# A change to a kernel

A Trainium2 kernel in raw Bass. Each change is traced through the code before it is run; then its result is given, and at the end why.

## The inputs

From the reference program:

~~~python
D_MODEL = 1024
BATCH = 1
SEQ = 256
DEPTH = 2
N_EVEN = (DEPTH + 1) // 2
N_ODD = DEPTH // 2
NORM_EPS = 1e-6
SSD_HEAD_DIM = 64
SSD_HEADS = 16
SSD_GROUPS = 2
SSD_HEADS_PER_GROUP = SSD_HEADS // SSD_GROUPS
SSD_STATE = 128
SSD_CHUNK = 128
CONV_WIDTH = 4
D_SSM = SSD_HEADS * SSD_HEAD_DIM
CONV_DIM = D_SSM + 2 * SSD_GROUPS * SSD_STATE
GLA_HEADS = 4
GLA_KEY_DIM = D_MODEL // 2
GLA_VAL_DIM = D_MODEL
GLA_HEAD_K = GLA_KEY_DIM // GLA_HEADS
GLA_HEAD_V = GLA_VAL_DIM // GLA_HEADS
GLA_GATE_RANK = 16
GLA_GATE_NORM = 16.0
GLA_CHUNK = 64
IN_SIZES = (D_SSM, CONV_DIM, SSD_HEADS, GLA_KEY_DIM, GLA_KEY_DIM, GLA_VAL_DIM, GLA_VAL_DIM, GLA_GATE_RANK)
IN_COLS = sum(IN_SIZES)
MIX_WIDTH = D_SSM + GLA_VAL_DIM
MLA_HEADS = 16
MLA_NOPE = 64
MLA_ROPE = 32
MLA_V = 64
MLA_Q_RANK = 384
MLA_KV_RANK = 256
ROPE_THETA = 10000.0
ATTN_BLOCK = 128
FFN_HIDDEN = -(-(8 * D_MODEL) // (3 * 256)) * 256
N_RET_HEADS = 4
RET_HEAD_DIM = 128
RET_WIDTH = N_RET_HEADS * RET_HEAD_DIM
def setup_inputs(seed=0):
    out = dict(first_inputs(seed))
    for name, value in second_inputs(seed + 1).items():
        if name != "x":
            out[name + "_2"] = value
    return out
def setup_inputs(seed=0):
    import zlib
    import numpy as np
    out = dict(_drawn_inputs(seed))
    spreads = {}
    factors = {'ssd_norm': 3.811,
     'gla_gk_b': 2.731,
     'gla_norm': 6.016,
     'mix_norm_odd': 8.0,
     'q_lora_norm': 8.0,
     'kv_lora_norm': 8.0,
     'q_nope_norm': 8.0,
     'q_rope_norm': 8.0,
     'k_nope_norm': 8.0,
     'k_rope_norm': 8.0,
     'ffn_norm': 2.72,
     'ret_norm_g_2': 31.237,
     'pool_scale_2': 22.693,
     'conv_b_pw1_2': 31.591,
     'conv_b_dw_2': 46.308,
     'conv_ln_g_2': 108.736,
     'conv_ln_b_2': 200.0,
     'conv_b_pw2_2': 200.0,
     'mixer_norm_g_2': 2.877,
     'ffn_norm_g_2': 8.0}
    for name, (base, spread) in spreads.items():
        noise = np.random.default_rng([zlib.crc32(name.encode()), seed]).standard_normal(out[name].shape)
        drawn = base * np.exp(spread * noise) if base else spread * noise
        out[name] = jnp.asarray(drawn.astype(out[name].dtype))
    for name, factor in factors.items():
        out[name] = (out[name] * factor).astype(out[name].dtype)
    return out
~~~

## The kernel

This version passes the check below. Parts that the changes do not touch are left out, as marked.

~~~python
from contextlib import ExitStack
import numpy as np
import concourse.bass as bass
from concourse import mybir
F32 = mybir.dt.float32
F32R = mybir.dt.float32r
I32 = mybir.dt.int32
U32 = mybir.dt.uint32
ALU = mybir.AluOpType
ACT = mybir.ActivationFunctionType
AX = mybir.AxisListType.X
P = 128
# ... lines 13 to 64 left out
def chunk_numbers():
    seen, out = {}, {}
    for n, part in enumerate(PLAN):
        i = seen.get(part[0], 0)
# ... lines 69 to 83 left out
class Tally:
# ... lines 85 to 91 left out
    def sig(self, key, *names, by=1):
        n = self.count.get(key, 0) + by
# ... lines 94 to 98 left out
    def at(self, name):
        return self.value.get(name, (None, 0))
# ... lines 101 to 108 left out
class Ring:
    def __init__(self, spots):
        self.over = tuple(range(8))
        self.turn = 0
        self.tenant = {}
        self.kept = set()
        self.spots = spots
    def take(self, name, bank=None, keep=False):
        if bank is None:
            while self.over[self.turn % len(self.over)] in self.kept:
                self.turn += 1
            bank = self.over[self.turn % len(self.over)]
            self.turn += 1
        gone = self.tenant.get(bank)
        self.tenant[bank] = name + ".gone"
        self.spots[name] = bank
        if keep:
            self.kept.add(bank)
        return bank, gone
class Room:
    def __init__(self, arena):
        self.arena, self.at = arena, 0
    def __call__(self, n, *shape):
        a = self.arena[:, self.at:self.at + n]
        self.at += n
        assert self.at <= self.arena.shape[1], self.at
        return cut(a, *shape) if shape else a
def cut(ap, a, b=None):
    if b is None:
        return ap.rearrange("p (a b) -> p a b", a=a)
    return ap.rearrange("p (a b c) -> p a b c", a=a, b=b)
def bc(ap, shape, axis):
    return ap.unsqueeze(axis).to_broadcast(shape)
def f32(ap):
    return ap.bitcast(F32)
class SsdTiles:
    def __init__(self, arena):
        room = Room(arena)
        self.xbc = room(12 * 259, 12)
        self.xs = room(2048, 2)
        self.bt = room(256, 2)
        self.zs, self.gs, self.v = room(2048, 2), room(2048, 2), room(2048, 2)
        self.q, self.k, self.X, self.U = (room(1024) for _ in range(4))
        self.kend = room(1024, 2)
        self.S = room(1536, 2, 3)
        self.sT = room(1024)
        self.xdte = room(1024)
        self.M = room(1536, 3)
        self.pv = room(1024, 2)
        self.cb4 = room(128)
        self.glT = room(256)
        small = room(32 * 14)
        self.w2 = room(512)
        a = 12 * 259 + 2304 + 2048
        self.acc = cut(arena[:, a:a + 3072], 12)
        self.xdt = cut(arena[:, 0:2048], 2)
        (self.dtr, self.nabs, self.u, self.w1, self.lw, self.dm, self.e0, self.dt, self.a, self.ea, self.acol,
         self.eac, self.dec) = [small[:, 32 * i:32 * i + 32] for i in range(13)]
class FfnTiles:
    def __init__(self, arena):
        self.gr, self.ur = arena[:, 0:512], arena[:, 512:1024]
        self.sg = cut(arena[:, 1024:2048], 2)
        self.hh = cut(arena[:, 2048:3072], 2)
        self.dg, self.rb = arena[:, 3072:3328], arena[:, 3328:3584]
        self.rb2 = bc(self.rb, [P, 2, 256], 1)
class MlaTiles:
    def __init__(self, arena):
        room = Room(arena)
        self.c1 = room(NC1)
        self.cq = room(1344, 2)
        self.qt = room(3072, 2, 16)
        self.kf = room(3072, 2, 16)
        self.v = room(2048, 2)
        self.o = room(2048, 2)
        self.qT = room(4096, 16)
        self.kT = room(4096, 16)
        self.Sb = [room(512) for _ in range(3)]
        self.PT = [room(512) for _ in range(2)]
        self.sqb = [room(512) for _ in range(2)]
        self.stats = room(32 * 4)
        self.kr = room(64, 2)
        self.tabs = [room(32, 2) for _ in range(8)]
# ... lines 191 to 198 stand in the diff
        self.c2 = room(NC2)
        room(2048)
        self.q, self.k, self.v, self.g, self.u, self.tq, self.tk = (room(1024, 2) for _ in range(7))
        self.qT, self.kT = room(1024, 4), room(1024, 4)
        self.Ms = room(1024, 2)
        self.kd, self.sta = room(512), room(512)
        self.tmp = room(512)
        self.pw = room(512)
        self.yT = room(1024, 4)
        self.cs, self.sn = room(128, 2), room(128, 2)
        self.ang, self.kk = room(128), room(128)
        self.ps = room(4)
        self.bst = room(48)
        self.mv = room(16)
        self.pi = self.ps[:, 0:2].bitcast(I32)
    def cst(self, name):
        a, n = C2[name]
        return self.c2[:, a:a + n]
ON_PE = (7, 8, 8, 8, 8, 9, 13, 18)
ON_POOL = (7, 8, 7, 8, 7, 8, 7, 3)
ON_DVE = tuple(30 - a - b for a, b in zip(ON_PE, ON_POOL))
FIRST = (10, 7, 7, 7, 7, 7, 6, 15)
DIAG0 = tuple(sum(ON_PE[:i]) for i in range(8))
NX = 12
AHEAD = 1
class ConfTiles:
    def __init__(self, arena):
        room = Room(arena)
        self.rows = room(1024)
        self.up = room(8 * 286, 8)
        self.cv = room(2048, 8)
        self.dn = room(2048, 2)
        self.sg = room(512, 2)
        self.bst = room(24)
        self.mv = room(4)
        self.part = room(256 * 3, 3)
        self.prod = room(256 * NX, NX)
        self.diag = room(2048 * len(DIAG_LOADS), 16 * len(DIAG_LOADS))
SSD_UNITS = [(c, g, hh) for c in range(2) for g in range(2) for hh in range(2)]
MLA_BLOCKS = [("q", 0, 16, 32, 64), ("q", 0, 8, 64, 0), ("q", 8, 8, 64, 0), ("k", 0, 8, 64, 0), ("k", 8, 8, 64, 0),
              ("v", 0, 8, 64, 0), ("v", 8, 8, 64, 0)]
MLA_ROUNDS = [x for h in range(0, 16, 4) for x in ((0, h, 4), (1, h, 2), (1, h + 2, 2))]
KV_SLOTS = (8, 9, 10, 11, 0)
def build(nc, d_x, d_ws, d_cols, d_c0, d_c1, d_c2, d_gkw2, d_poolw, d_rows, d_pos, d_diag, d_out):
    ctx = ExitStack()
    with ctx:
        def sb(name, shape, dt=F32):
            return ctx.enter_context(nc.sbuf_tensor(name, shape, dt))
        raw = sb("raw", [P, NR, CH])
        whi = sb("whi", [P, NH, CH], F32R)
        wlo = sb("wlo", [P, NH, CH], F32R)
        both = sb("both", [P, SLOTS, 512], F32R)
        ahi, alo = both[:, :, 0:256], both[:, :, 256:512]
        xt = sb("xt", [P, 2, 1024])
        cols = sb("cols", [P, NCOL])
        c0 = sb("c0", [P, NC0])
        st = sb("st", [P, 256])
        arena_at = nc.sbuf_base
        arena = sb("arena", [P, 24700])
        ahead = nc.alloc_sbuf_tensor_at("ahead", [P, 13312], F32R, offset=arena_at + 4 * 7808)
        early, a = {}, 0
        for n in EARLY:
            w = PLAN[n][2] * PLAN[n][4]
            early[n] = [ahead[:, a + i * w:a + i * w + w] for i in range(2)]
            a += 2 * w
        banks = [ctx.enter_context(nc.psum_tensor(f"pb{i}", [P, 512], F32)) for i in range(8)]
        keys = [f"{e}.{s}" for e in ("pe", "act", "dve", "pool") for s in STAGES]
        keys += ["act.hi", "dve.lo"] + [f"sp.raw{i}" for i in range(NR)] + [f"sp.{n}" for n in LOADS] + ["sp.out"]
        tally = Tally({k: ctx.enter_context(nc.semaphore("s_" + k.replace(".", "_"))) for k in keys})
        sig, at, last = tally.sig, tally.at, tally.last
        spots = {}
        ssd, ffn, mla, ret, conf = (T(arena) for T in (SsdTiles, FfnTiles, MlaTiles, RetTiles, ConfTiles))
        final_g = arena[:, 6144:7168]
        final_x = cut(arena[:, 4096:6144], 2)
        ones = c0[:, C0["ones"][0]:C0["ones"][0] + 128]
        ident = c0[:, 0:128]
        UM = c0[:, C0["U"][0]:C0["U"][0] + 128]
        gmask = c0[:, C0["gmask"][0]:C0["gmask"][0] + 128].bitcast(U32)
        reset = c0[:, C0["reset"][0]:C0["reset"][0] + 256]
        mhalf = st[:, 128:129]
# ... lines 279 to 286 left out
        def bank(name):
            return banks[spots.get(name, 0)]
# ... lines 289 to 341 left out
        def pe_program(e):
# ... lines 343 to 664 left out
            def mla_stage():
# ... lines 666 to 674 left out
                def project(bi):
                    kind, h0, nh, d, o0 = MLA_BLOCKS[bi]
                    kk, base = (3, 0) if kind == "q" else (2, 3)
                    n = CHUNK["w_uq", bi] if kind == "q" else CHUNK["w_ukv", (bi - 3) // 2]
                    wh, wl = weights(n)
                    cc = 512 if bi in (4, 6) else 0
                    for t in range(2):
                        b = claim(f"pj{bi}.{t}")
                        for k in range(kk):
                            if bi in (0, 3) and t == 0:
# ... lines 685 to 688 left out
                        fin = t == 1 and (kind == "q" or bi in (4, 6))
                        m.then_inc(*sig(key, f"pjm{bi}.{t}", *([f"done{n}"] if fin else [])))
                def turn_heads(hp):
                    for name, src in (("q", T.qt), ("k", T.kf)):
                        b = claim(f"{name}t{hp}")
                        e.wait_ge(*at("heads.rope" if name == "q" else "k.rope"))
                        e.wait_ge(*at(f"heads{hp // 4}"))
# ... lines 696 to 734 left out
                for bi in range(1, 6):
                    project(bi)
# ... lines 737 to 760 left out
            def ret_stage():
# ... lines 762 to 789 left out
                def values():
                    for t in range(2):
                        b = claim(f"bi{t}", keep=True)
# ... lines 793 to 922 left out
        def act_program(e):
# ... lines 924 to 932 left out
            def own():
                e.wait_ge(*last("act"))
# ... lines 935 to 1142 left out
            def mla_stage():
# ... lines 1144 to 1168 left out
                def values(bi):
                    for t in range(2):
                        e.wait_ge(*at(f"pjm{bi}.{t}"))
                        run(key, f"pj{bi}.{t}.gone", T.v[:, t, 512 * bi - 2560:512 * bi - 2048], bank(f"pj{bi}.{t}")[:, :],
                            ACT.Copy, scale=st[:, 10 + t:11 + t])
                    tally.value[f"mla.v{bi - 5}"] = at(f"pj{bi}.1.gone")
                for bi in range(5):
                    for t in range(2):
                        i = 2 * bi + t
                        e.wait_ge(*at(f"pjm{bi}.{t}"))
                        if i == 0:
                            own()
                        if bi in (0, 3):
                            e.wait_ge(*at("mla.rkv" if bi else "mla.rq"))
                        if i >= 2:
                            e.wait_ge(*at(f"red{i - 2}"))
                        a = (8 if bi < 3 else 10) + t
                        run(key, f"hsq{i}", T.sqb[t], bank(f"pj{bi}.{t}")[:, :], ACT.Square, scale=st[:, a:a + 1])
                        if i:
                            root(key, i - 1)
                    if bi == 0:
# ... lines 1190 to 1193 left out
                def turn_heads(hp):
                    e.wait_ge(*at(f"qT{hp}"))
                    run(key, f"qh{hp}", T.qT[0:96, 2 * hp:2 * hp + 2, :], cut(bank(f"qt{hp}")[0:96, :], 2), ACT.Copy,
                        scale=col("qfull", 0, 1, 96))
                    tally.value[f"qt{hp}.gone"] = at(f"qh{hp}")
# ... lines 1199 to 1235 left out
            def root(key, i):
                bi, (kind, h0, nh, d, o0) = i // 2, MLA_BLOCKS[i // 2]
# ... lines 1238 to 1363 left out
        def dve_program(e):
            def own():
                e.wait_ge(*last("dve"))
# ... lines 1367 to 1374 left out
            def tt(key, names, out, a, b, op):
                e.tensor_tensor(out, a, b, op).then_inc(*sig(key, *names))
# ... lines 1377 to 1387 left out
            def sum_squares(key, s, t):
                e.wait_ge(*at(f"sq{s}.{t}1"))
                tt(key, [f"ss{s}.{t}"], st[:, 4 + t:5 + t], st[:, 2 * t:2 * t + 1], st[:, 2 * t + 1:2 * t + 2], ALU.add)
# ... lines 1391 to 1406 left out
            def residual(key, s, t, part=range(2)):
                for c in part:
                    e.wait_ge(*at(f"sum{s}.{t}{c}"))
                    v = xt[:, t, half(c)]
                    tt(key, [f"x{s + 1}.{t}{c}"], v, v, bank(f"out{s}.{t}{c}")[:, :], ALU.add)
# ... lines 1412 to 1423 left out
            def ssd_stage():
# ... lines 1425 to 1441 left out
                def conv(j):
                    for w in range(3):
                        for ft in (2 * j, 2 * j + 1):
                            e.wait_ge(*at(f"cvd{ft}" if w else f"acc{ft}"))
                            stt(key, ["conv", f"cvd{ft}"], T.acc[:, ft, :], T.xbc[:, ft, w:w + 256],
                                col("conv_w", 12 * w + ft), T.acc[:, ft, :], ALU.mult, ALU.add)
# ... lines 1448 to 1457 left out
                def masked(n):
# ... lines 1459 to 1471 left out
                    tt(key, [f"masked{n}"], cut(m, 4), cut(m, 4), bc(T.cb4, [P, 4, 128], 1), ALU.mult)
                def add_y(c, g):
                    gsl = half(g)
                    if c == 1:
# ... lines 1476 to 1478 left out
                        tt(key, [f"off{g}.gone"], cut(tmp, 8), cut(bank(f"off{g}")[:, :], 8),
                           bc(T.eac[:, 16 + 8 * g:24 + 8 * g], [P, 8, 64], 2), ALU.mult)
                        own()
                        tt(key, [], T.xs[:, 1, gsl], T.xs[:, 1, gsl], tmp, ALU.add)
                    e.wait_ge(*at(f"y{4 * c + 2 * g + 1}"))
                    own()
                    tt(key, [f"Y{c}{g}", f"Y{c}{g}.gone"], T.xs[:, c, gsl], T.xs[:, c, gsl], bank(f"Y{c}{g}")[:, :],
                       ALU.add)
                def states(h):
# ... lines 1488 to 1494 left out
                    stt(key, [f"stB{h}.gone"], s_[:, 1, :], s_[:, 0, :], T.dec[:, 4 * h + 1:4 * h + 2],
                        bank(f"stB{h}")[:, 0:256], ALU.mult, ALU.add)
                    own()
                    stt(key, [f"S{h}", f"stA{h}.gone"], s_[:, 2, :], s_[:, 1, :], T.dec[:, 4 * h + 2:4 * h + 3],
                        bank(f"stA{h}")[:, 256:512], ALU.mult, ALU.add)
# ... lines 1500 to 1507 left out
                for j in range(6):
                    lo(3 + j)
                    conv(j)
                    if j == 0:
                        e.wait_ge(*at("glT"))
                        for t in range(2):
                            tt(key, ["glT.gone"], T.dtr[:, 16 * t:16 * t + 16], bank("glT")[:, 32 * t + 16:32 * t + 32],
                               col("dt_bias", 0, 16), ALU.add)
                        own()
                        stt(key, ["nabs"], T.nabs, T.dtr, -1.0, T.dtr, ALU.mult, ALU.min)
                    if j == 1:
                        e.wait_ge(*at("u"))
                        ts(key, ["w1"], T.w1, T.u, 1.0, ALU.add)
# ... lines 1521 to 1525 left out
                        tt(key, [], T.dm, T.dm, T.e0, ALU.add)
                        own()
                        recip(key, [], T.dm)
                    if j == 2:
                        e.wait_ge(*at("lw"))
                        own()
                        tt(key, [], T.lw, T.lw, T.e0, ALU.add)
# ... lines 1533 to 1537 left out
                        stt(key, [], T.dt, T.dtr, 0.0, T.lw, ALU.max, ALU.add)
                        e.wait_ge(*at("ea"))
                        own()
                        stt(key, ["a"], cut(T.a, 2), cut(T.dt, 2), -1.0, bc(T.ea[:, 0:16], [P, 2, 16], 1), ALU.mult,
# ... lines 1542 to 1545 left out
                    if j == 4:
# ... lines 1547 to 1551 left out
                        ts(key, ["U2"], T.U, T.U, 1.0, ALU.add)
# ... lines 1553 to 1556 left out
                for i in range(4):
                    lo(9 + i)
                    if i == 0:
                        own()
                        for h in range(4):
                            hs = slice(256 * h, 256 * h + 256)
                            e.tensor_tensor_scan(T.X[:, hs], reset, T.U[:, hs], 0.0, ALU.mult, ALU.add).then_inc(
# ... lines 1564 to 1566 left out
                for t in range(2):
                    e.wait_ge(*at(f"xs{t}1.gone"))
                    tt(key, ["xdt"], cut(T.xdt[:, t, :], 16), cut(T.xs[:, t, :], 16),
                       bc(T.dt[:, 16 * t:16 * t + 16], [P, 16, 64], 2), ALU.mult)
                    own()
                    tt(key, [], cut(T.xs[:, t, :], 16), cut(T.xs[:, t, :], 16),
                       bc(col("d_skip", 0, 16), [P, 16, 64], 2), ALU.mult)
# ... lines 1574 to 1644 left out
                        i = 8 + 2 * c + g
                        ts(key, ["ys"], T.zs[:, c, half(g)], T.zs[:, c, half(g)], st[:, i:i + 1], ALU.mult)
                for j in range(7):
                    lo(CHUNK["w_out", 0] + j + 2)
                    if j < 6:
                        turn(j + 2)
            def ffn_stage(f):
                s, key = 2 * f + 1, f"dve.ffn{f}"
                def add_halves(name, out):
                    for i in range(2):
                        v = out[:, 256 * i:256 * i + 256]
                        e.wait_ge(*at(f"{name}.{i}.fix"))
                        tt(key, [f"{name}.{i}.gone"], v, v, bank(f"{name}.{i}")[:, 0:256], ALU.add)
                opening(key, s, "ffn_norm" if f < 2 else "ffn_norm_g", 8 * (f % 2), CHUNK[f"up{f}", 0])
                for j in range(12):
                    if j < 11:
                        if j > 1:
                            lo(CHUNK[f"gate{f}", j] + 2)
                        add_halves(f"f{f}.g{j}", ffn.gr)
                        if j == 0:
                            e.wait_ge(*at(f"r{s}"))
                            for t in range(2):
                                ts(key, [f"f{f}.dg"], ffn.dg[:, 128 * t:128 * t + 128], ident, st[:, 4 + t:5 + t], ALU.mult)
                            lo(CHUNK[f"gate{f}", 0] + 2)
                            e.wait_ge(*at(f"f{f}.rb.gone"))
                        own()
                        tt(key, [f"f{f}.g{j}"], cut(ffn.gr, 2), cut(ffn.gr, 2), ffn.rb2, ALU.mult)
                        lo(CHUNK[f"up{f}", j] + 2)
                        add_halves(f"f{f}.u{j}", ffn.ur)
                        own()
                        tt(key, [], cut(ffn.ur, 2), cut(ffn.ur, 2), ffn.rb2, ALU.mult)
                        e.wait_ge(*at(f"f{f}.s{j}"))
                        if j >= 2:
                            e.wait_ge(*at(f"f{f}.hhi{j - 2}.1"))
                        own()
                        tt(key, [f"f{f}.h{j}"], ffn.hh[:, j % 2, :], ffn.sg[:, j % 2, :], ffn.ur, ALU.mult)
                        if j < 10:
                            lo(CHUNK[f"down{f}", j - 1] + 2 if j else CHUNK[f"gate{f}", 1] + 2)
                        for i in range(2):
                            slot = 8 + (2 * j + i) % 4
                            e.wait_ge(*at(f"f{f}.hhi{j}.{i}"))
                            tt(key, [f"f{f}.hlo{j}.{i}"], alo[:, slot, :], ffn.hh[:, j % 2, 256 * i:256 * i + 256],
                               f32(ahi[:, slot, :]), ALU.subtract)
                        for n in EARLY:
                            if EARLY[n] == CHUNK[f"up{f}", j] + 3:
                                lo(n)
                    if j == 10:
                        lo(CHUNK[f"down{f}", 9] + 2)
                if f > 1:
                    lo(CHUNK[f"down{f}", 10] + 2)
                    residual(key, s, 0)
                    if f == 3:
                        sum_squares(key, 8, 0)
                    residual(key, s, 1)
            def mla_stage():
                key, T = "dve.mla", mla
                n0 = CHUNK["w_dqkv", 0]
                opening(key, 2, "mix_norm_odd", 0, n0 + 1)
                e.wait_ge(*at("in.c1"))
                for i, (tab, a) in enumerate(((T.cos, 0), (T.sin, 16), (T.cos, 16), (T.sin, 0))):
                    tt(key, ["tabs"], T.tabs[4 + i], tab, bc(col("k_rope_norm", a, 16), [P, 2, 16], 1), ALU.mult)
                tt(key, [], T.cosq[:, :, 0:16], T.cos, bc(col("q_rope_norm", 0, 16), [P, 2, 16], 1), ALU.mult)
                tt(key, [], T.cosq[:, :, 16:32], T.cos, bc(col("q_rope_norm", 16, 16), [P, 2, 16], 1), ALU.mult)
                stt(key, [], T.sinq[:, :, 0:16], T.sin, -1.0, bc(col("q_rope_norm", 16, 16), [P, 2, 16], 1), ALU.mult, ALU.mult)
                tt(key, [], T.sinq[:, :, 16:32], T.sin, bc(col("q_rope_norm", 0, 16), [P, 2, 16], 1), ALU.mult)
                lo(n0 + 2)
                lo(CHUNK["w_ukv", 1])
                fill(key, "cqT.0", [8, 9], ["cqhi0", "cqhi1"], ["cqlo0", "cqlo1"], [col("q_lora", 0), col("q_lora", 1)])
                fill(key, "cqT.1", [10], ["cqhi2"], ["cqlo2"], [col("q_lora", 2)])
                lo(CHUNK["w_o", 0])
                e.wait_ge(*at("mla.rk"))
                for t in range(2):
                    ts(key, [f"kr{t}"], T.kr[:, t, :], T.cq[:, t, 640:672], st[:, 12 + t:13 + t], ALU.mult)
                def scales(i):
                    a = 16 * i if i < 2 else 32 + 8 * (i - 2)
                    return T.stats[:, a:a + MLA_BLOCKS[i // 2][2]]
                def turn_up(i):
                    e.wait_ge(*at(f"root{i}"))
                    recip(key, [], scales(i))
                def finish(i):
# ... lines 1725 to 1744 stand in the diff
                        if i >= 2:
                            turn_up(i - 2)
                        e.wait_ge(*at(f"hsq{i}"))
                        e.tensor_reduce(scales(i), cut(T.sqb[t], MLA_BLOCKS[bi][2]), AX, ALU.add).then_inc(
                            *sig(key, f"red{i}"))
                        if i >= 2:
                            finish(i - 2)
# ... lines 1752 to 1759 stand in the diff
                def turn_heads(hp):
                    e.wait_ge(*at(f"kT{hp}"))
                    ts(key, [f"kh{hp}", f"kt{hp}.gone"], T.kT[0:96, 2 * hp:2 * hp + 2, :], cut(bank(f"kt{hp}")[0:96, :], 2),
                       col("kfull", 0, 1, 96), ALU.mult, sc, ALU.mult)
                def attend(i):
                    t, h0, nh = MLA_ROUNDS[i]
                    nk = 128 * (t + 1)
                    S = T.Sb[i % 3]
                    m = mx[:, 16 * t + h0:16 * t + h0 + nh]
                    e.wait_ge(*at(f"Sm{i}"))
                    if i >= 3:
                        e.wait_ge(*at(f"PT{i - 3}"))
                    tt(key, [f"S{i}.gone"], cut(S, nh), cut(bank(f"S{i}")[:, :], nh),
                       bc(T.maskadd[:, 256 - nk:256], [P, nh, nk], 1), ALU.add)
                    own()
                    e.tensor_reduce(m, cut(S, nh), AX, ALU.max, negate=True).then_inc(*sig(key, f"m{i}"))
                def turn_p(i):
                    if i % 2:
                        e.wait_ge(*at(f"PT{i}"))
                        if i >= 2:
                            e.wait_ge(*at(f"mixm{i - 2}"))
                        copy(key, [f"cp{i}", f"P{i}.gone"], T.PT[1], bank(f"P{i}")[:, :])
                def mix(i):
                    t, h0, nh = MLA_ROUNDS[i]
                    g = h0 // 8
                    if (h0 + nh) % 8 == 0:
                        c = 16 * t + 8 * g
                        e.wait_ge(*at(f"mixm{i}"))
                        recip(key, [], sums[:, c:c + 8])
                        own()
                        tt(key, [f"mix{t}{g}.gone", f"att{g}.{t}"], cut(T.o[:, t, half(g)], 8),
                           cut(bank(f"mix{t}{g}")[:, :], 8), bc(sums[:, c:c + 8], [P, 8, 64], 2), ALU.mult)
                turn_heads(0)
                turn_heads(1)
                for i in range(15):
                    if i < 12:
                        attend(i)
                    if i % 3 < 2 and i < 9:
                        turn_heads(2 + 2 * (i // 3) + i % 3)
                    if i in (2, 5):
                        lo(CHUNK["w_o", 1 + i // 3])
                    if 2 <= i < 14:
                        turn_p(i - 2)
                    if i >= 3:
                        mix(i - 3)
                def turn(j):
                    s0 = 8 + (2 * j) % 4
                    fill(key, f"at{j}.0", [s0, s0 + 1], [f"ahi{j}.0", f"ahi{j}.1"], [f"alo{j}.0", f"alo{j}.1"],
                         [None, None])
                turn(0)
                for j in range(3):
                    turn(j + 1)
                    if j:
                        lo(CHUNK["w_o", j] + 2)
            def ret_stage():
                key, T = "dve.ret", ret
                opening(key, 4, "mixer_norm_g", 0, CHUNK["ret_w_in", 1])
                p1, p2 = 6.28125, 0.0019340515136718750
                p3 = 2 * np.pi - p1 - p2
                def angles(off, dst, name):
                    fl = dst.rearrange("p a b -> p (a b)")
                    own()
                    ts(key, [], T.kk, T.ang, 1 / (2 * np.pi), ALU.mult, off, ALU.add)
                    own()
                    ts(key, [], T.kk, T.kk, 12582912.0, ALU.add)
                    own()
                    ts(key, [], T.kk, T.kk, 12582912.0, ALU.subtract)
                    own()
                    stt(key, [], fl, T.kk, -p1, T.ang, ALU.mult, ALU.add)
                    own()
                    stt(key, [], fl, T.kk, -p2, fl, ALU.mult, ALU.add)
                    own()
                    stt(key, [], fl, T.kk, -p3, fl, ALU.mult, ALU.add)
                    own()
                    ts(key, [], fl, fl, off * 2 * np.pi, ALU.add)
                    own()
                    ts(key, [name], fl, fl, 3.1415925, ALU.min, -3.1415925, ALU.max)
                def rotate(src, rot, t, name):
                    s4, r4 = cut(src[:, t, :], 4), cut(rot[:, t, :], 4)
                    x1, x2 = s4[:, :, 0:64], s4[:, :, 64:128]
                    cb, sb_ = bc(T.cs[:, t, :], [P, 4, 64], 1), bc(T.sn[:, t, :], [P, 4, 64], 1)
# ... lines 1841 to 1850 left out
                    tt(key, [name], r4[:, :, 64:128], r4[:, :, 64:128], tmp4, ALU.add)
                for i in range(5):
# ... lines 1853 to 1870 left out
                    if i == 3:
                        own()
                        tt(key, ["kd"], cut(T.kd, 4), cut(T.tk[:, 0, :], 4), bc(T.cst("kdec"), [P, 4, 128], 2), ALU.mult)
# ... lines 1874 to 1900 left out
                tt(key, ["cross.gone"], cut(ro[:, 1, :], 4), cut(bank("cross")[:, :], 4),
                   bc(T.cst("qdec"), [P, 4, 128], 2), ALU.mult)
                e.wait_ge(*at("bim1"))
                own()
                tt(key, ["bi1.gone"], ro[:, 1, :], ro[:, 1, :], bank("bi1")[:, :], ALU.add)
# ... lines 1906 to 1925 left out
            def conf_stage():
# ... lines 1927 to 1934 left out
                def tap(ft, w, a=0, b=256):
# ... lines 1936 to 1938 left out
                    stt(key, [name] + ([f"acc{ft}.gone"] if end and b == 256 else []), T.cv[:, ft, a:b] if end else acc,
                        T.up[:, ft, w + a:w + b], col("w_dw", 8 * w + ft), acc, ALU.mult, ALU.add)
# ... lines 1941 to 1947 left out
                def gated(ft):
                    e.wait_ge(*at(f"sg{ft}"))
                    stt(key, [f"up{ft}", f"p1.{ft}.gone"], T.up[:, ft, 30:286], bank(f"p1.{ft}")[:, 0:256], col("b_pw1", ft),
                        T.sg[:, ft % 2, :], ALU.add, ALU.mult)
                def add_taps(ft, name, a=0, b=256):
                    e.wait_ge(*at(f"{name}.m"))
                    e.wait_ge(*at(f"dwt{ft}" + (f".{a // 128}" if ft == 7 else "")))
                    tt(key, [("dx" if ON_POOL[ft] and ft < 7 else "dw") + name[2:], f"{name}.gone"], T.cv[:, ft, a:b], T.cv[:, ft, a:b],
                       bank(name)[:, 0:b - a], ALU.add)
# ... lines 1957 to 2000 left out
                losses(0, range(0, 2))
                stats_of(1, 1)
                aggregate(1)
                losses(0, range(2, 4))
                normal(1, 0)
                losses(0, range(4, 8))
                normal(1, 1)
                losses(1, range(3))
                lo(CHUNK["pw2", 2])
                losses(1, range(3, 8))
                e.wait_ge(*at("in.rows"))
                for t in range(2):
                    tt(key, [], xt[:, t, :], xt[:, t, :], T.rows, ALU.add)
                lo(CHUNK["pw2", 3])
                lo(CHUNK["pw2", 3] + 1)
                own()
            ssd_stage()
            ffn_stage(0)
            mla_stage()
            ffn_stage(1)
            ret_stage()
            ffn_stage(2)
            conf_stage()
            ffn_stage(3)
            sum_squares("dve.end", 8, 1)
            e.wait_ge(*at("in.fg"))
            for t in range(2):
                e.wait_ge(*at(f"r8.{t}"))
                stt("dve.end", [f"end.{t}"], final_x[:, t, :], xt[:, t, :], st[:, 4 + t:5 + t], final_g, ALU.mult, ALU.mult)
        def pool_program(e):
            e.memset(mhalf, -0.5).then_inc(*sig("pool.ssd"))
            def own():
                e.wait_ge(*last("pool"))
            def tt(key, names, out, a, b, op):
                e.tensor_tensor(out, a, b, op).then_inc(*sig(key, *names))
            def power(key, name, ap):
                own()
                tt(key, [name], ap, ap, mhalf.to_broadcast([P, ap.shape[1]]), ALU.pow)
            def rstd(key, name, ap, n):
                e.tensor_scalar(ap, ap, 1.0 / n, EPS, ALU.mult, ALU.add).then_inc(*sig(key))
                power(key, name, ap)
            def rstd_x(key, s):
                for t in range(2):
                    e.wait_ge(*at(f"ss{s}.{t}"))
                    rstd(key, f"r{s}.{t}", st[:, 4 + t:5 + t], 1024)
            def rope(key, x1, x2, tab, ra, rb, name):
                cg1, sg2, cg2, sg1 = tab
                tt(key, [], ra, x2, sg2, ALU.mult)
                tt(key, [], rb, x1, sg1, ALU.mult)
                own()
                tt(key, [], x1, x1, cg1, ALU.mult)
                tt(key, [], x2, x2, cg2, ALU.mult)
                own()
                tt(key, [], x1, x1, ra, ALU.subtract)
                tt(key, [name], x2, x2, rb, ALU.add)
            def ssd_stage():
                key, T = "pool.ssd", ssd
                rstd_x(key, 0)
                e.wait_ge(*at("hi0"))
                tt(key, ["lo0"], wlo[:, 0, 0:256], raw[:, 0, 0:256], f32(whi[:, 0, 0:256]), ALU.subtract)
                e.wait_ge(*at("hi1"))
                tt(key, ["lo1.b"], wlo[:, 1, 1024:2048], raw[:, 1, 1024:2048], f32(whi[:, 1, 1024:2048]), ALU.subtract)
                e.memset(T.xbc[:, :, 0:3], 0.0).then_inc(*sig(key, "zpad"))
                e.memset(T.sT[:, :], 0.0).then_inc(*sig(key, "zsT"))
                for h in range(4):
                    e.wait_ge(*at(f"osq{h}"))
                    rstd(key, f"rh{h}", st[:, 12 + 2 * h:14 + 2 * h], 256)
                e.wait_ge(*at("zsq"))
                rstd(key, "rz", st[:, 8:12], 512)
            def mla_stage():
                key, T = "pool.mla", mla
                rstd_x(key, 2)
                e.wait_ge(*at("qsq"))
                rstd(key, "mla.rq", st[:, 8:10], 384)
                e.wait_ge(*at("ksq"))
                rstd(key, "mla.rkv", st[:, 10:12], 256)
                rstd(key, "mla.rk", st[:, 12:14], 32)
                e.wait_ge(*at("kr1"))
                rope(key, T.kr[:, :, 0:16], T.kr[:, :, 16:32], T.tabs[4:8], cut(T.PT[0][:, 0:32], 2),
                     cut(T.PT[1][:, 0:32], 2), "kr.rope")
# ... lines 2081 to 2086 stand in the diff
                rstd(f"pool.ffn{f}", f"r{s}", st[:, 4:6], 1024)
            ssd_stage()
            rstd_both(0)
            mla_stage()
            rstd_both(1)
            rstd_x("pool.ret", 4)
            for t in range(2):
                vv = cut(ret.mv[:, 8 * t:8 * t + 8], 4)[:, :, 1]
                e.wait_ge(*at(f"mv{t}"))
                e.tensor_scalar(vv, vv, EPS, None, ALU.add).then_inc(*sig("pool.ret"))
                power("pool.ret", f"rr{t}", vv)
            rstd_both(2)
            rstd_x("pool.conf", 6)
            made = 0
            def join(ft, name, a, b):
                e.wait_ge(*at(f"dx{name}"))
                tt("pool.conf", [f"dw{name}", f"part.gone{ft}"], conf.cv[:, ft, a:b], conf.cv[:, ft, a:b],
                   conf.part[:, ft % 3, a:b], ALU.add)
            for ft in range(8):
                acc = conf.part[:, ft % 3, :]
                for i in range(1, ON_POOL[ft]):
                    if i == 1:
                        e.wait_ge(*at(f"part{ft}"))
                    else:
                        own()
                    e.wait_ge(*at(f"prod{made}"))
                    tt("pool.conf", [f"summed{made}", f"sum{ft}"], acc, acc, conf.prod[:, made % NX, :], ALU.add)
                    made += 1
                if ft and ft < 7 and ON_POOL[ft - 1]:
                    own()
                    join(ft - 1, f"{ft - 1}", 0, 256)
            for t in range(2):
                own()
                join(6, f"6.{t}", 128 * t, 128 * t + 128)
                vv = conf.mv[:, 2 * t + 1:2 * t + 2]
                e.wait_ge(*at(f"cmv{t}"))
                e.tensor_scalar(vv, vv, EPS, None, ALU.add).then_inc(*sig("pool.conf"))
                power("pool.conf", f"cr{t}", vv)
            rstd_both(3)
            rstd_x("pool.end", 8)
        for program in (sp_program, pe_program, act_program, dve_program, pool_program):
            program(Dry())
        tally.again()
        block = ctx.enter_context(nc.Block())
        block.sync(sp_program)
        block.tensor(pe_program)
        block.vector(dve_program)
        block.scalar(act_program)
        block.gpsimd(pool_program)
def shape_constants():
    i = np.arange(P)
    c0 = np.zeros((P, NC0), np.float32)
    c0[:, 0:128] = np.eye(P)
    c0[:, 128:256] = i[:, None] <= i[None, :]
    c0[:, 256:384] = (i[:, None] <= i[None, :]) & (i[:, None] // 64 == i[None, :] // 64)
    c0[:, 384:640] = (np.arange(256) % 64 != 0)[None, :]
    c0[:, 640:768] = 1.0
    c0[:, 768] = EPS
    c1 = np.zeros((P, NC1), np.float32)
    c1[:, 128:256] = np.where(i[None, :] <= i[:, None], 0.0, -1e30)
    inv = (1.0 / (np.float32(10000.0) ** (np.arange(0, 32, 2, dtype=np.float32) / np.float32(32)))).astype(np.float32)
    ang = (np.arange(256, dtype=np.float32)[:, None] * inv[None, :]).astype(np.float32).astype(np.float64)
    c1[:, 256:288] = np.cos(ang).reshape(2, P, 16).transpose(1, 0, 2).reshape(P, 32)
    c1[:, 288:320] = np.sin(ang).reshape(2, P, 16).transpose(1, 0, 2).reshape(P, 32)
    c2 = np.zeros((P, NC2), np.float32)
    lg = np.log1p(-(2.0 ** (-5.0 - np.arange(4))))
    rel = i[None, :] - i[:, None]
    for h in range(4):
        c2[:, 128 * h:128 * h + 128] = np.where(rel >= 0, np.exp(lg[h] * np.maximum(rel, 0)), 0.0) * 128.0 ** -0.5
        c2[:, 512 + h] = np.exp(lg[h] * (127.0 - i)) * 128.0 ** -0.5
        c2[:, 516 + h] = np.exp(lg[h] * (i + 1.0))
    f = np.arange(64, dtype=np.float32)
    c2[:, 520:584] = (np.float32(10000.0) ** (-f / np.float32(64)))[None, :]
    t = np.arange(256)
    for gi, w in enumerate((2, 4, 8, 16)):
        s = t[:, None]
        band = ((s <= t[None, :]) & (s > t[None, :] - w)) / np.minimum(t + 1, w)[None, :] - (s == t[None, :])
        c2[:, 584 + 384 * gi:584 + 384 * gi + 256] = band[0:128]
        c2[:, 584 + 384 * gi + 256:584 + 384 * gi + 384] = band[128:256, 128:256]
    return c0, c1, c2
# ... lines 2167 to 2210 left out
    for name, key in (("qfull", "q_nope_norm"), ("kfull", "k_nope_norm")):
# ... lines 2212 to 2246 left out
~~~

## The check

Each version is built for the chip and then run in the instruction-level simulator with its race detector on. The run must end, and the outputs must be finite and agree with the reference within bounds. A version can fail by a data race, a semaphore race, a deadlock, NaN or inf, wrong values, a read of memory that it has not written, or a refusal by the build. The simulator fills memory that was never written with NaN and refuses most reads of bytes that still belong to an earlier tile. The race detector takes semaphore waits and drains, with what follows from them, as order. Queue order serves between TensorE's matmuls and transposes, except in the row-tile case below; on another engine it does not order a compute instruction's write after an earlier compute instruction's read, whatever the distance. It also counts as data races, when nothing orders them, two engines on one PSUM bank and 32-partition quadrant, reads included; two matmuls from different row tiles of one tiling mode into one bank and quadrant; and two Pool instructions in which different Q7 cores both read or both write the same 16 partitions, the cores being counted from each operand's start partition. A wait on an engine's compute instruction covers its earlier compute instructions. Most reads of SBUF or PSUM bytes last written under another tensor's name are refused, padding included.

## Change 1, to the kernel above

~~~diff
--- before.py
+++ after.py
@@ -191,8 +191,7 @@
         self.maskadd = self.c1[:, 0:256]
         self.cos, self.sin = cut(self.c1[:, 256:288], 2), cut(self.c1[:, 288:320], 2)
         self.cosq, self.sinq = room(64, 2), room(64, 2)
-        a = 320 + 1344 + 6144
-        self.swap = arena[:, a:a + 1024].rearrange("p (t h e) -> p t h e", t=2, h=16)
+        self.swap = self.o[:, 0, :].rearrange("p (t h e) -> p t h e", t=2, h=16)
 class RetTiles:
     def __init__(self, arena):
         room = Room(arena)
@@ -1725,20 +1724,11 @@
                     bi, t = i // 2, i % 2
                     kind, h0, nh, d, o0 = MLA_BLOCKS[bi]
                     dst = (T.qt if kind == "q" else T.kf)[:, t, h0:h0 + nh, o0:o0 + d]
-                    names = {1: ["qrope"], 7: ["heads0"], 9: ["heads1"]}.get(i, [])
+                    names = {0: ["qrope0"], 1: ["qrope1"], 7: ["heads0"], 9: ["heads1"]}.get(i, [])
                     a = (8 if kind == "q" else 10) + t
                     own()
                     stt(key, [f"pj{bi}.{t}.gone"] + names, dst, cut(bank(f"pj{bi}.{t}")[:, :], nh), st[:, a:a + 1],
                         bc(scales(i), [P, nh, d], 2), ALU.mult, ALU.mult)
-                def rope():
-                    x = T.qt[:, :, :, 64:96]
-                    own()
-                    tt(key, [], T.swap[:, :, :, 0:16], x[:, :, :, 16:32], bc(T.sinq[:, :, 0:16], [P, 2, 16, 16], 2), ALU.mult)
-                    tt(key, [], T.swap[:, :, :, 16:32], x[:, :, :, 0:16], bc(T.sinq[:, :, 16:32], [P, 2, 16, 16], 2), ALU.mult)
-                    own()
-                    tt(key, [], x, x, bc(T.cosq, [P, 2, 16, 32], 2), ALU.mult)
-                    own()
-                    tt(key, ["heads.rope"], x, x, T.swap, ALU.add)
                 for bi in range(5):
                     for t in range(2):
                         i = 2 * bi + t
@@ -1752,8 +1742,6 @@
                     if bi == 0:
                         fill(key, "kvT.0", [11, 0], ["kvhi0", "kvhi1"], ["kvlo0", "kvlo1"],
                              [col("kv_lora", 0), col("kv_lora", 1)])
-                    if bi == 1:
-                        rope()
                 for i in (8, 9):
                     turn_up(i)
                     finish(i)
@@ -2081,6 +2069,15 @@
                 own()
                 for t in range(2):
                     e.tensor_copy(T.kf[:, t, :, 64:96], bc(T.kr[:, t, :], [P, 16, 32], 1)).then_inc(*sig(key, "k.rope"))
+                for t in range(2):
+                    x, y = T.qt[:, t, :, 64:96], T.swap[:, t]
+                    e.wait_ge(*at(f"qrope{t}"))
+                    tt(key, [], y[:, :, 0:16], x[:, :, 16:32], bc(T.sinq[:, t, 0:16], [P, 16, 16], 1), ALU.mult)
+                    tt(key, [], y[:, :, 16:32], x[:, :, 0:16], bc(T.sinq[:, t, 16:32], [P, 16, 16], 1), ALU.mult)
+                    own()
+                    tt(key, [], x, x, bc(T.cosq[:, t, :], [P, 16, 32], 1), ALU.mult)
+                    own()
+                    tt(key, ["heads.rope"], x, x, y, ALU.add)
             def rstd_both(f):
                 s = 2 * f + 1
                 e.wait_ge(*at(f"ss{s}.1"))
~~~

### Trace

1. Hunks in order.
 - `MlaTiles`: `swap` moves from arena column 320 + 1344 + 6144 = 7808 to `self.o[:, 0, :]`, still viewed as `t=2, h=16, e=32`.
 - DVE `finish`: the name `qrope` on i = 1 becomes `qrope0` on i = 0 and `qrope1` on i = 1.
 - DVE: `rope()` is deleted, with its four products and sums, its `own()` waits and its `heads.rope` signal.
 - DVE: the call of `rope()` at `bi == 1` goes.
 - Pool `mla_stage`: after `k.rope`, a loop over t does four instructions on `T.qt[:, t, :, 64:96]`, `T.swap[:, t]`, `T.sinq`, `T.cosq`, waiting on `qrope{t}` and signalling `heads.rope`.

2. Addresses. `Room` gives c1 0..320 (the old offset has 320 for it), cq 320..1664, qt 1664..4736, kf 4736..7808, v 7808..9856, o 9856..11904. The old swap was v's first half. The new one is 9856..10880, with t = 0 in 9856..10368 and t = 1 in 10368..10880. `o[:, 0, :]` has 1024 columns = 2·16·32, so the rearrange fits. No storage is added.

3. Does another name live on those bytes? `ahead` starts at `arena_at + 4 * 7808` and covers 7808..21120. It holds the hi and lo halves of the `EARLY` chunks, and the `EARLY` table is left out. Sizes give a hint: three `w_uq` chunks of 3·512 = 1536 plus one `w_ukv` chunk of 2·1024 = 2048 is 6656, and twice that is 13312, the exact width. In chunk order `w_uq` 0 has hi at 7808..9344 and lo at 9344..10880. Under that layout the new swap lies wholly in the lo half of `w_uq` 0 and ends at its last column. The layout is an inference from the widths, not a printed line.

4. Can Pool overwrite that lo half while TensorE still reads it? The last reader would be projection block 0, t = 1, signalled by `pjm0.1`. Pool's first write waits on `qrope0`, raised by `finish(0)`. At first sight `finish(0)` needs only `pjm0.0`, leaving `pj0.1` exposed. Hand run of the DVE loop: i = 0 reduces only, i = 1 reduces only; at i = 2 it does `turn_up(0)`, `e.wait_ge(*at(f"hsq{i}"))` with i = 2, the reduce, and then `finish(0)`. On ACT, `hsq2` comes after `e.wait_ge(*at(f"pjm{bi}.{t}"))` with bi = 1, t = 0. TensorE completes matmuls in program order, so `pjm1.0` stands behind all of `pj0.1`. The exposure closes through the `hsq2` wait. For t = 1, `finish(1)` runs at i = 3 behind `hsq3` and `pjm1.1`.

5. Had the first region belonged to `w_uq` 1, `qrope0` would prove only `pjm1.0`, and `pj1.1` could still be reading. Chunk order makes that unlikely; the deciding lines are left out.

6. Who else writes v or o meanwhile? ACT `values(5)` writes `T.v`, 7808..9856, no longer shared with swap. qT starts at 11904. PT, used by `rope` for k, starts at 20096 + 1536 = 21632. None meets 9856..10880.

7. First proper use of `T.o`: DVE `mix(i)` writes `T.o[:, t, half(g)]` after `mixm{i}`. The first such i has h0 + nh = 8, after attention matmuls on transposed q. TensorE's `turn_heads` for q does `e.wait_ge(*at("heads.rope"))` before those, and `mixm` follows on that queue. So Pool's last read of swap precedes DVE's write of o. Uninitialised reads: both 16-column halves of `y` are written under `arena` before `y` is read, after an `own()`.

8. Which value does `heads.rope` carry? The loop signals it twice under `pool.mla`. `k.rope` is likewise signalled twice and waited on once, and `heads.rope` is used the same way. The body of `sig` is partly left out, but the `value`/`count` pair and the dry pass before `tally.again()` point to the last count. TensorE, built before Pool, therefore waits for the t = 1 sum. Each wait sits on an increasing Pool count; no clear or second incrementer is added.

9. Pool ordering inside one trip, t = 0. The wait on `qrope0` covers the DVE write of `qt[:, 0, :, 64:96]`. The two products write disjoint halves of y and read x. `own()` then waits on `last("pool")` before x is overwritten, so the write after read is ordered by a semaphore. A second `own()` precedes the sum, which reads x and y. Trip t = 1 touches other columns of qt and swap, so it needs no wait on trip 0. The Trainium skill's GPSIMD page warns that consecutive Pool instructions are not a barrier between cores; here every operand starts at partition 0, and each dependency has a wait anyway.

10. `sinq` and `cosq`: DVE writes them before the `cqT.0` fill, and a wait on a later DVE instruction covers earlier ones. Could they overlap other tiles? They come last in the room and are unchanged. Shapes: `T.sinq[:, t, 0:16]` is [P, 16], broadcast at axis 1 to [P, 16, 16], matching `y[:, :, 0:16]`; `cosq[:, t, :]` becomes [P, 16, 32], matching x. `T.swap[:, t]` leaves [P, 16, 32]. All are SBUF fp32, none PSUM, and multiply, add and subtract are already used on Pool.

11. DVE beside Pool on `qt`: `finish(2..5)` writes columns 0:64 of each head while Pool touches 64:96. The bytes are disjoint.

12. Does anything depend on the removed DVE block? `heads.rope` has its waiter on TensorE, still fed. The plain name `qrope` has no printed waiter; the old `rope()` used `own()`. A hidden waiter cannot be excluded, but none is visible. The next `own()` calls on DVE follow `last("dve")`, whose counts are remade from the code. The K side waits on `k.rope` and `heads{hp // 4}`; `heads0` at i = 7 still follows the q blocks i = 2..5.

13. Could Pool's new position cycle? Pool waits on `kr1`, produced before the DVE block loop, then on `qrope0` and `qrope1` at DVE i = 2 and 3. Those need `root0` and `root1`, `hsq2` and `hsq3`, and bank claims. Scaling by `st[:, 8..11]` needs `mla.rq` and `mla.rkv`, which Pool issues before `kr1`. Nothing up to i = 3 visibly waits on `k.rope` or `heads.rope`; TensorE takes those only in `turn_heads`. Pool's next work is `ss3.1`, needed much later. No cycle.

14. Arithmetic: y's first half is x2·(−sin·w2), the second x1·(sin·w1), then x·cos·w + y. The same sum as before, per t, after `finish` has applied the scales.

15. Weighing: the riskiest new access is Pool's write of swap over `ahead` bytes after only `qrope0`. It is closed by `e.wait_ge(*at(f"hsq{i}"))` at i = 2 ahead of `finish(0)`, given the inferred layout. The remaining doubt is the hidden `EARLY` order and a hidden waiter on `qrope`; were the order otherwise, a data race would be the failure. The forecast is that the version passes.

Verdict before the run: it passes the check (chance of passing: 87 in 100).

### Result

The version passed the check.

## Why change 1 passed

A near version failed with a data race:

~~~text
RaceCondition: Single-core race (core 0)
WRITE(arena) without proper synchronization with prior op READ(arena) which is Pool instruction #48, but this WRITE is only synchronized with Pool instructions through #36.
Prior Instruction I-13045 :  PL TensorTensor wait:S[s_pool_mla]>=21 out=[dt.float32@arena_set+1728:[[24700, 128], [96, 16], [1, 32]]] in=[dt.float32@arena_set+1728:[[24700, 128], [96, 16], [1, 32]], dt.float32@arena_set+7808:[[24700, 128], [1, 512]]] op=AluOpType.add  update:S[s_pool_mla]++1
[cut]
~~~

From that version to this one:

~~~diff
--- before.py
+++ after.py
@@ -192,6 +192,5 @@
         self.cos, self.sin = cut(self.c1[:, 256:288], 2), cut(self.c1[:, 288:320], 2)
         self.cosq, self.sinq = room(64, 2), room(64, 2)
-        a = 320 + 1344 + 6144
-        self.swap = arena[:, a:a + 1024].rearrange("p (t h e) -> p t h e", t=2, h=16)
+        self.swap = self.o[:, 0, :].rearrange("p (t h e) -> p t h e", t=2, h=16)
 class RetTiles:
     def __init__(self, arena):
~~~

The easiest place to break is the storage that Pool's scratch `T.swap` borrows.

In the near version it began at arena column 7808, the first half of `T.v`. The message names Pool's t = 0 sum: it writes at 1728 (the `qt` base 1664 plus 64) and reads 512 columns at 7808. The writer is not named. It is likely ACT's `values(5)`, which writes `T.v[:, 0, 0:512]` after `pjm5.0` with no printed wait on `heads.rope`. On `s_pool_mla` the sum is the 22nd increment and `mla.rk` the 10th. That gap of 12 matches #48 against #36, so the writer likely knew Pool only through `mla.rk`.

Before the change `rope()` ran on DVE ahead of `red4`, and ACT's `e.wait_ge(*at(f"red{i - 2}"))` covered it.

Here `self.swap = self.o[:, 0, :]...` starts at 9856. The printed DVE writes to `T.o` come in `mix`, first at round 3, behind `e.wait_ge(*at(f"mixm{i}"))`. TensorE waits on `heads.rope` in `turn_heads` for q before the attention products, so Pool's last read precedes them.

The deciding rule is the check's: waits and what follows from them give order, and ACT's queue has none with Pool's.

On a chip. No chip run of this version is shown, and a pass in the simulator leaves that open.

The trace in hindsight. The forecast was right. Step 7 decided it, tying `mixm` to `heads.rope`; step 6 noted that `values(5)` writes 7808..9856, "no longer shared with swap", but did not say that sharing would race. Steps 3 to 5 rested on an `EARLY` layout inferred from widths, steps 7 and 8 partly on left-out lines (the attention code and the body of `sig`). The pass settles for the simulator that the `ahead` bytes under the new swap do not race, that the last `heads.rope` count serves and that no hidden waiter on `qrope` broke the build or the run.

To carry over. When work moves to another engine and keeps borrowed scratch, find the next writer of those bytes and check that its waits reach the new engine's last read; waits on the old engine no longer cover it.
